# A change to a kernel

A Trainium2 kernel in raw Bass. Each change is traced through the code before it is run; then its result is given, and at the end why.

## The inputs

From the reference program:

~~~python
D_MODEL = 1024
BATCH = 1
SEQ = 512
DEPTH = 2
EPS = 1e-6
GRID_W = 64
D_MIX = D_MODEL
HEAD_DIM = 64
ATT_HEADS = (D_MIX // 2) // HEAD_DIM
ATT_KV_HEADS = 2
ATT_GROUP = ATT_HEADS // ATT_KV_HEADS
ATT_WIDTH = ATT_HEADS * HEAD_DIM
KV_WIDTH = ATT_KV_HEADS * HEAD_DIM
ATT_SCALE = HEAD_DIM ** -0.5
Q_BLOCK = 128
ROPE_THETA = 10000.0
ROPE_AXIS_DIM = HEAD_DIM // 2
HGRN_WIDTH = D_MIX // 4
HGRN_DK = 64
HGRN_DV = 64
HGRN_HEADS = HGRN_WIDTH // HGRN_DV
HGRN_CHUNK = 16
CONV_WIDTH = D_MIX - ATT_WIDTH - HGRN_WIDTH
CONV_KERNEL = 31
CONV_PAD = (CONV_KERNEL - 1) // 2
D_FF = 4 * D_MODEL
IN_COLS = ATT_WIDTH + 2 * KV_WIDTH + 5 * HGRN_WIDTH + 2 * CONV_WIDTH
ROT_DIM = HEAD_DIM // 4
ROPE_THETA_2 = 500000.0
NORM_EPS = 1e-6
NEG_INF = -1e30
NSA_HEADS = 8
NSA_GROUPS = 2
NSA_HPG = NSA_HEADS // NSA_GROUPS
CMP_LEN = 32
CMP_STRIDE = 16
CMP_HIDDEN = 256
SLC_LEN = 64
SLC_TOPN = 8
WINDOW = 256
SB_HEADS = 8
GLA_HEADS = 4
GLA_DK = 64
GLA_DV = 128
GLA_RANK = 16
GLA_TAU = 16.0
def setup_inputs(seed=0):
    out = dict(first_inputs(seed))
    for name, value in second_inputs(seed + 1).items():
        if name != "x":
            out[name + "_2"] = value
    return out
def setup_inputs(seed=0):
    import zlib
    import numpy as np
    out = dict(_drawn_inputs(seed))
    spreads = {}
    factors = {'q_norm': 8.0,
     'k_norm': 8.0,
     'conv_b': 3.014,
     'conv_ln_b': 5.975,
     'norm_mix_2': 4.705,
     'b_gate_2': 8.0,
     'nsa_cmp_pos_k_2': 8.0,
     'nsa_cmp_pos_v_2': 17.612,
     'nsa_cmp_wk1_2': 3.882,
     'nsa_cmp_wk2_2': 3.671,
     'gla_b_alpha_2': 4.363,
     'gla_norm_2': 8.0,
     'fox_b_f_2': 46.613,
     'norm_ff_2': 3.64,
     'norm_final_2': 7.995}
    for name, (base, spread) in spreads.items():
        noise = np.random.default_rng([zlib.crc32(name.encode()), seed]).standard_normal(out[name].shape)
        drawn = base * np.exp(spread * noise) if base else spread * noise
        out[name] = jnp.asarray(drawn.astype(out[name].dtype))
    for name, factor in factors.items():
        out[name] = (out[name] * factor).astype(out[name].dtype)
    return out
~~~

## The kernel

This version passes the check below. Parts that the changes do not touch are left out, as marked.

~~~python
from contextlib import ExitStack
import numpy as np
import concourse.bass as bass
from concourse import mybir
F32 = mybir.dt.float32
F32R = mybir.dt.float32r
BF16 = mybir.dt.bfloat16
I32 = mybir.dt.int32
U8 = mybir.dt.uint8
ALU = mybir.AluOpType
ACT = mybir.ActivationFunctionType
AX_X = mybir.AxisListType.X
P = 128
# ... lines 14 to 17 left out
DEPTH = 2
HD = 64
EPS = 1e-6
UNIT = 1024
WB = 3
# ... lines 23 to 41 left out
CONV_BEFORE = [max((b + 1 for b in range(i) if CONV_TAPS[b][1] == j), default=0) for i, (_, j) in enumerate(CONV_TAPS)]
FB = FF // D
SCALE = float(HD) ** -0.5
NEG = -1e30
SCRATCH = 2048
ALIGN = 128
BYTES = {F32: 4, F32R: 4, I32: 4, BF16: 2, U8: 1}
CONSTS = ["ident", "ones", "pair_ones", "rot1", "rot2", "neg_tri", "neg_ones",
          "causal_neg", "window_neg", "later_neg", "later_one"]
LEVELS = [64, 32, 16, 8, 4, 2, 1]
V1 = {}
_at = 0
for _name, _n in (("norm_mix", 8), ("norm_mlp", 8), ("q_norm", 1), ("k_norm", 1), ("lb_f0", 2), ("lb_f1", 2),
                  ("lb_b0", 2), ("lb_b1", 2), ("hgrn_norm", 2), ("conv_b", 2), ("ln_g", 2), ("ln_b", 2),
                  ("conv_w", 62)):
    V1[_name] = _at
    _at += _n
NV1 = _at
V2 = {}
_at = 0
for _name, _n in (("norm_mix", 8), ("norm_ff", 8), ("b_gate", 32), ("pe_k", 16), ("pe_v", 16), ("b_alpha", 2),
                  ("gla_norm", 1), ("fox_b", 1), ("final", 8)):
    V2[_name] = _at
    _at += _n
NV2 = _at
QUADS = 4
HALVES = 2
PRODUCTS = ("A11", "A12", "S1", "S4", "S2", "S3", "A22")
X_SLOT = dict(A11=0, A12=1, S1=2, S4=3, S2=0, S3=1, A22=2)
# ... lines 71 to 76 stand in the diff
PRODUCT_BANK = dict(A11=0, A12=2, S1=4, S4=4, S2=0, S3=0, A22=0)
# ... lines 78 to 85 stand in the diff
FF_GROUPS += [(f"up{FB - 1}", [(8, 1)] * 8), (f"down{FB - 1}", [(8, 1)] * 8)]
GROUPS1 = [("first_in", [(8, 1)] * 12), ("late_in", [(8, 1)] * 8), ("out", [(8, 1)] * 8)] + FF_GROUPS
ROTATED = (0, 1, 2, 3, 6, 8)
MIX = ([(8, 1)] * 4 + [(4, 2)] * 2) * 2
GROUPS2 = [("nsa_in", [(8, 1)] * 11), ("stick_in", [(8, 1)] * 12), ("mix0", MIX),
           ("gla_in", [(8, 1)] * 12), ("mix1", MIX), ("fox_in", [(8, 1)] * 12), ("mix2", MIX),
           ("gate3", [(8, 1)] * 8), ("mix3", [(4, 2)] * 4), ("out", [(8, 1)] * 8)] + FF_GROUPS
LAYERS = 2 * DEPTH
def plan_units():
    units, first_tile, first_mul, quads_at, n = [], {}, {}, {}, 0
    for layer in range(LAYERS):
        j = 0
        for group, shapes in GROUPS1 if layer < DEPTH else GROUPS2:
            first_tile[layer, group] = n
            if group.startswith("mul"):
                b = int(group[3:])
                first_mul[layer, b], quads_at[layer, b] = len(units), j
                units += [(layer, -1, group, nk, ntile, n) for nk, ntile in shapes]
                j += QUADS * HALVES
                continue
            for nk, ntile in shapes:
                units.append((layer, j, group, nk, ntile, n))
                n += ntile
                j += 1
    return units, first_tile, first_mul, quads_at
UNITS, FIRST_TILE, FIRST_MUL, QUADS_AT = plan_units()
def mul_of(u):
    layer, _, group, _, _, _ = UNITS[u]
    if not group.startswith("mul"):
        return None
    b = int(group[3:])
    return layer * (FB - 1) + b, u - FIRST_MUL[layer, b]
RANK = []
for _u in range(len(UNITS)):
    RANK.append((RANK[-1] if RANK else -1) + (mul_of(_u) is None))
BY_RANK = [u for u in range(len(UNITS)) if mul_of(u) is None]
def ranges(kind, qt):
    return {"full": (0, NT), "causal": (0, qt + 1), "window": (max(0, qt - 2), qt + 1), "fox": (0, qt + 1)}[kind]
def program(nc, given, out):
# ... lines 125 to 129 left out
    with ctx:
        used = {}
        def sb(name, shape, dt=F32, scope=ctx):
            used[name] = used.get(name, 0) + 1
# ... lines 134 to 148 left out
        quads = sb("quads", [P, QUADS, HALVES, UNIT])
        rstd = sb("rstd", [P, T])
        w_raw = sb("w_raw", [P, 2, UNIT])
        w_hi = sb("w_hi", [P, WB, UNIT], F32R)
        w_lo = sb("w_lo", [P, WB, UNIT], F32R)
# ... lines 154 to 178 left out
        hi_split, lo_split, lo_split_dve = sem("hi_split"), sem("lo_split"), sem("lo_split_dve")
        quad_loaded = [sem(f"quad_loaded{i}") for i in range(QUADS)]
        w_summed, mul_used = sem("w_summed"), sem("mul_used")
        mid_made, x_summed, x_high, x_low = sem("mid_made"), sem("x_summed"), sem("x_high"), sem("x_low")
        product_ready, product_taken = sem("product_ready"), sem("product_taken")
# ... lines 184 to 207 left out
        def link(eng, ins):
            s = dve_chain if eng is nc.vector else act_chain
            key = "dve" if eng is nc.vector else "act"
# ... lines 211 to 214 left out
        def up(s, n=1):
            total[s.num] = total.get(s.num, 0) + n
            return s
        def since(s):
            return begin.get(s.num, 0)
        def new_layer():
            begin.update(total)
        pe, act, dve, pool, sp = nc.tensor, nc.scalar, nc.vector, nc.gpsimd, nc.sync
# ... lines 223 to 226 left out
        def mul_raw(layer, name, half):
            if name in W_EXTRA:
                return extras[layer][:, W_EXTRA[name], half, :]
            return quads[:, W_QUAD[name], half, :]
        def split_hi(u):
            if u >= len(UNITS):
                return
            _, _, _, nk, ntile, _ = UNITS[u]
            if mul_of(u) is None:
                w, at = nk * ntile * P, RANK[u]
                act.wait_ge(w_loaded[at % 2], 16 * (at // 2 + 1))
                raw = w_raw[:, at % 2, 0:w]
            else:
                w, (g, m) = UNIT, mul_of(u)
                name, half = PRODUCTS[m // HALVES], m % HALVES
                if name in W_SUM:
                    act.wait_ge(w_summed, 4 * HALVES * g + W_SUM[name] + half + 1)
                else:
                    act.wait_ge(quad_loaded[W_QUAD[name]], 16 * HALVES * (g + 1))
                raw = mul_raw(UNITS[u][0], name, half)
            if u >= WB:
                before = mul_of(u - WB)
                if before is None:
                    n = UNITS[u - WB][5] + UNITS[u - WB][4] - 1
                    act.wait_ge(acc_ready[n % 2], n // 2 + 1)
                elif before[1] % HALVES == 0:
                    act.wait_ge(mul_used, len(PRODUCTS) * before[0] + before[1] // HALVES + 1)
                else:
                    act.wait_ge(product_ready, MULS * before[0] + before[1] + 1)
# ... lines 256 to 262 stand in the diff
        def split_lo_dve(u):
            _, _, _, nk, ntile, _ = UNITS[u]
            w = nk * ntile * P
            dve.wait_ge(hi_split, u + 1)
            if mul_of(u) is None:
                raw = w_raw[:, RANK[u] % 2, 0:w]
            else:
                m = mul_of(u)[1]
                w, raw = UNIT, mul_raw(UNITS[u][0], PRODUCTS[m // HALVES], m % HALVES)
            dve.tensor_tensor(w_lo[:, u % WB, 0:w], raw, w_hi[:, u % WB, 0:w], ALU.subtract)\
                .then_inc(lo_split_dve, 1)
        def load_unit(u):
            layer, j, _, nk, ntile, _ = UNITS[u]
            w, at = nk * ntile * P, RANK[u]
            if at >= 2:
                wait_lo(sp, BY_RANK[at - 2])
            sp.dma_start(w_raw[:, at % 2, 0:w], (w1_in if layer < DEPTH else w2_in)[layer % DEPTH, j, :, 0:w])\
                .then_inc(w_loaded[at % 2], 16)
# ... lines 281 to 287 stand in the diff
                n = FIRST_TILE[layer, "out"] + NK - 1
                sp.wait_ge(acc_ready[n % 2], n // 2 + 1)
            for half in range(HALVES):
                sp.dma_start(quads[:, q, half, :],
                             (w1_in if layer < DEPTH else w2_in)[layer % DEPTH, QUADS_AT[layer, b] + HALVES * q + half, :, :])\
                    .then_inc(quad_loaded[q], 16)
        def load_vec(layer):
            n = NV1 if layer < DEPTH else NV2
            sp.dma_start(vecs[layer % 2][:, 0:n], (vec1_in if layer < DEPTH else vec2_in)[layer % DEPTH])\
                .then_inc(vec_loaded, 16)
        def load_weights(layer):
            for u, unit in enumerate(UNITS):
                if unit[0] == layer and u >= 2 and mul_of(u) is None:
                    load_unit(u)
# ... lines 302 to 308 stand in the diff
        def split_lo(layer):
# ... lines 310 to 316 stand in the diff
        class Group:
            def __init__(self, layer, group, operands=None):
                self.operands = operands or (lambda nk: (hH, hL))
                self.tiles = [(u, t, x[5] + t) for u, x in enumerate(UNITS) if (x[0], x[2]) == (layer, group)
                              for t in range(x[4])]
                self.first = self.tiles[0][2]
                self.k = 0
            def some(self, tile, ks, ready, opens, closes):
                u, t, n = self.tiles[tile]
                _, _, _, nk, ntile, _ = UNITS[u]
                H, Lo = self.operands(nk)
                if opens:
                    wait_lo(pe, u)
                    if n >= 2:
                        pe.wait_ge(acc_free[n % 2], n // 2)
                for j, k in enumerate(ks):
                    ready(k)
                    c = k * ntile * P + t * P
                    wh, wl = w_hi[:, u % WB, c:c + P], w_lo[:, u % WB, c:c + P]
                    pe.matmul(acc[n % 2][:, :], wh, H[:, k, :], start=(opens and j == 0), stop=False)
                    pe.matmul(acc[n % 2][:, :], wl, H[:, k, :], start=False, stop=False)
                    last = pe.matmul(acc[n % 2][:, :], wh, Lo[:, k, :], start=False, stop=(closes and j == len(ks) - 1))
                if closes:
                    last.then_inc(acc_ready[n % 2], 1)
            def products(self, count=None, ready=None, sums=None):
                for _ in range(len(self.tiles) if count is None else min(count, len(self.tiles))):
                    self.part(NK, ready, sums)
                    ready = sums = None
            def part(self, count, ready=None, sums=None):
                if self.tiles:
                    u, t, n = self.tiles[0]
                    _, _, _, nk, ntile, _ = UNITS[u]
                    H, Lo = self.operands(nk)
# ... lines 350 to 353 left out
                    for k in range(self.k, min(nk, self.k + count)):
                        if ready:
                            ready(k)
                        c = k * ntile * P + t * P
# ... lines 358 to 360 left out
                        last = pe.matmul(acc[n % 2][:, :], wh, Lo[:, k, :], start=False, stop=(k == nk - 1))
# ... lines 362 to 364 left out
                    if self.k == nk:
# ... lines 366 to 368 left out
            def evacuate(self, take, count=None):
                for _ in range(len(self.tiles) if count is None else min(count, len(self.tiles))):
                    u, _, n = self.tiles.pop(0)
                    dve.wait_ge(acc_ready[n % 2], n // 2 + 1)
                    take(n - self.first, acc[n % 2], acc_free[n % 2], n // 2 + 1)
                    if u + 2 < len(UNITS) and by_dve(u + 2) and mul_of(u + 2) is None:
                        split_lo_dve(u + 2)
            def split_ahead(self, count=None):
                for _ in range(len(self.tiles) if count is None else min(count, len(self.tiles))):
# ... lines 378 to 386 left out
        def scale_act(r, gains, y, sq, added):
            for k in range(NK):
                i = NK * r + k
                added(k)
                if gains is not None:
# ... lines 392 to 416 left out
        def out_pe(layer, early, late, ready, out_tiles=None):
            begun = out_tiles is not None
            out_tiles = out_tiles or Group(layer, "out")
            for ks in (late,) if begun else (early, late):
                for tile in range(2):
                    out_tiles.some(tile, ks, ready, ks is early, ks is late)
# ... lines 423 to 430 left out
                act.wait_ge(acc_free[n % 2], n // 2 + 1)
            act.preload_act_table_set(LOG_EXP)
            scale_act(2 * layer + 1, gains, y, sq, added)
            rstd_act(2 * layer + 1)
        def add_and_scale(r, tiles, y, hi, lo, sq, scaled=True):
            for k in range(NK + 1):
                if k < NK:
                    tiles.evacuate(add_to_x, 1)
                if k:
                    if scaled:
                        scale_dve(r, y, hi, lo, k - 1)
                    if scaled or k < NK:
                        add_square(r, sq, k - 1)
        def out_dve(layer, y, hi, lo, sq):
            add_and_scale(2 * layer + 1, Group(layer, "out"), y, hi, lo, sq)
        def h_ready(r):
            return lambda k: pe.wait_ge(h_split, NK * r + k + 1)
        def split_dve(hi, lo, src):
            link(dve, dve.tensor_copy(hi, src))
            link(dve, dve.tensor_tensor(lo, src, hi, ALU.subtract))
        def product_bank(name, t):
            return B[PRODUCT_BANK[name] + t]
        def products_pe(g, layer, b, XH, XL):
            for i, name in enumerate(PRODUCTS):
                for half in range(HALVES):
                    pe.wait_ge(x_low, SPLITS * g + split_after(name, 2 * half + 1))
                    u = FIRST_MUL[layer, b] + HALVES * i + half
                    wait_lo(pe, u)
# ... lines 459 to 468 stand in the diff
                            wh, wl = w_hi[:, u % WB, kk * T:kk * T + T], w_lo[:, u % WB, kk * T:kk * T + T]
                            bank, ends = product_bank(name, t)[:, :], half == HALVES - 1 and kk == 1
                            pe.matmul(bank, xh, wh, start=(name in OPENS and k == 0), stop=False, skip_group_check=True)
                            pe.matmul(bank, xl, wh, start=False, stop=False, skip_group_check=True)
                            last = pe.matmul(bank, xh, wl, start=False, stop=ends, skip_group_check=True)
                        if half == HALVES - 1:
                            last.then_inc(product_ready, 1)
                        elif t == 1:
                            last.then_inc(mul_used, 1)
        def rows_back_pe(layer, k, rows):
            if k == 0:
                pe.wait_ge(product_taken, MULS * (layer + 1) * (FB - 1))
            if k >= 2:
                pe.wait_ge(rows_taken, NK * layer + k - 1)
            for t in range(NT):
                last = pe.transpose(B[1 + k % 2][:, t * P:(t + 1) * P], rows[:, t, k * P:(k + 1) * P], ident)
            last.then_inc(rows_turned, 1)
        def mlp_pe(layer, H2, L2, midH, midL, XH, XL, rows, sq, behind=None):
            r = 2 * layer + 1
            for b in range(FB):
                ups = Group(layer, f"up{b}", lambda nk: (H2, L2))
                if b < FB - 1:
                    ups.products(ready=h_ready(r) if b == 0 else None,
                                 sums=(lambda k: sum_squares(r, sq) if k == NK - 1 else None) if b == 0 else None)
                    products_pe(layer * (FB - 1) + b, layer, b, XH, XL)
                    continue
                for k in range(NK):
                    ups.products(1)
                    rows_back_pe(layer, k, rows)
                down = Group(layer, f"down{b}", lambda nk: (midH, midL))
                ready = lambda k: pe.wait_ge(mid_ready, since(mid_ready) + k + 1)
                if behind is None:
# ... lines 501 to 505 left out
        def parts_of(mid, spare):
            first, second = slice(0, T // 2), slice(T // 2, T)
            temp = spare[:, :, :].rearrange("p a (h t) -> p (a h) t", h=2)
            return dict(A11=mid[:, 0:4, first], A12=mid[:, 4:8, first], A21=mid[:, 0:4, second], A22=mid[:, 4:8, second],
                        S1=mid[:, 0:4, second], S2=mid[:, 0:4, first], S4=mid[:, 4:8, first], S3=temp)
        def high_act(g, name, parts, XH, pair=None):
            slot, ks = X_SLOT[name], slice(pair, pair + 1) if name in BY_PAIR else slice(0, 4)
            if name in ("A11", "A12"):
                act.wait_ge(mid_made, NK * g + 2 * pair + (1 if name == "A11" else 2))
            elif name == "A22":
# ... lines 516 to 518 left out
            before = [x for x in PRODUCTS[:PRODUCTS.index(name)] if X_SLOT[x] == slot]
            if before:
                act.wait_ge(product_ready, MULS * g + HALVES * (PRODUCTS.index(before[-1]) + 1))
            elif g and pair == 0:
                before = [x for x in PRODUCTS if X_SLOT[x] == slot]
                act.wait_ge(product_ready, MULS * (g - 1) + HALVES * (PRODUCTS.index(before[-1]) + 1))
            act.activation(XH[:, slot, ks, :], parts[name][:, ks, :], ACT.Copy).then_inc(x_high, 1)
        HIGH_AT = {2: "S2", 4: "S3", 6: "A22"}
        def mlp_act(layer, gains, y, sq, XH, mid, spare, side=None, last=None):
            parts = parts_of(mid, spare)
            for b in range(FB - 1):
                g = layer * (FB - 1) + b
                ups = Group(layer, f"up{b}")
                for k in range(NK):
# ... lines 533 to 537 left out
                    for name in (("A12", "S1", "S4") if k % 2 else ("A11",)):
# ... lines 539 to 541 left out
                for m in range(MULS):
# ... lines 543 to 548 left out
            if gains is not None:
# ... lines 550 to 558 left out
        def mlp_dve(layer, midH, midL, XH, XL, mid, rows, spare, y, sq, side=None):
# ... lines 560 to 565 left out
            def x_sum(g, name, pair, first, second, op):
                n, ks = 16 * g + 4 * pair + X_SUM[name], slice(pair, pair + 1)
                dve.wait_ge(mid_made, NK * g + 2 * pair + (1 if name == "S3" else 2))
                if n:
                    dve.wait_ge(x_summed, n)
                dve.tensor_tensor(parts[name][:, ks, :], parts[first][:, ks, :], parts[second][:, ks, :], op)\
                    .then_inc(x_summed, 1)
            def low(g, name, pair=None):
                ks = slice(pair, pair + 1) if name in BY_PAIR else slice(0, 4)
                dve.wait_ge(x_high, SPLITS * g + split_after(name, pair))
                dve.tensor_tensor(XL[:, X_SLOT[name], ks, :], parts[name][:, ks, :], XH[:, X_SLOT[name], ks, :], ALU.subtract)\
                    .then_inc(x_low, 1)
            def w_low(b, m):
                if by_dve(FIRST_MUL[layer, b] + m):
                    split_lo_dve(FIRST_MUL[layer, b] + m)
            def w_sum(g, b, name, half):
                n = 4 * HALVES * g + W_SUM[name] + half
                more = extras[layer]
                first, second, into = dict(
                    S1=(quads[:, 2, half, :], quads[:, 0, half, :], more[:, 0, half, :]),
                    S3=(quads[:, 3, half, :], quads[:, 2, half, :], quads[:, 2, half, :]),
                    S2=(quads[:, 3, half, :], more[:, 0, half, :], more[:, 1, half, :]),
                    A22=(quads[:, 1, half, :], more[:, 1, half, :], quads[:, 1, half, :]))[name]
                if name == "A22":
                    wait_lo(dve, FIRST_MUL[layer, b] + HALVES * PRODUCTS.index("A12") + half)
                elif name in W_EXTRA and b:
                    wait_lo(dve, FIRST_MUL[layer, b - 1] + HALVES * PRODUCTS.index(name) + half)
                for q in dict(S1=(0, 2), S3=(3,), S2=(), A22=(1,))[name]:
                    dve.wait_ge(quad_loaded[q], 16 * HALVES * (g + 1))
# ... lines 595 to 604 stand in the diff
                    into = rows[:, 2 * half + t, n * T:n * T + T]
                    dve.tensor_tensor(into, product_bank(name, t)[:, :], into, ALU.add).then_inc(product_taken, 1)
            for b in range(FB - 1):
                g = layer * (FB - 1) + b
                ups = Group(layer, f"up{b}")
                for k in range(NK):
                    ups.evacuate(part, 1)
# ... lines 612 to 617 stand in the diff
                    else:
                        x_sum(g, "S1", pair, "A21", "A22", ALU.add)
                        low(g, "A12", pair)
                        x_sum(g, "S2", pair, "S1", "A11", ALU.subtract)
                        x_sum(g, "S4", pair, "A12", "S2", ALU.subtract)
                        if k == NK - 1:
# ... lines 624 to 649 stand in the diff
                low(g, "A22")
                w_low(b, 12)
                take(g, "S3")
                w_low(b, 13)
                take(g, "A22")
            def hidden(i, a, free, value):
                r = mid[:, i % 2, :]
                dve.scalar_tensor_tensor(r, a[:, :], 0.0, rstd[:, :], ALU.max, ALU.mult).then_inc(up(free), 1)
                dve.wait_ge(free, value)
                link(dve, dve.tensor_tensor(r, r, r, ALU.mult))
                link(dve, dve.tensor_copy(midH[:, i, :], r))
                dve.tensor_tensor(midL[:, i, :], r, midH[:, i, :], ALU.subtract).then_inc(up(mid_ready), 1)
            ups = Group(layer, f"up{FB - 1}")
            for k in range(NK):
                ups.evacuate(hidden, 1)
                dve.wait_ge(rows_turned, NK * layer + k + 1)
                dve.tensor_tensor(xT[:, k, :], B[1 + k % 2][:, :], xT[:, k, :], ALU.add).then_inc(rows_taken, 1)
            down = Group(layer, f"down{FB - 1}")
            dve.wait_ge(rows_taken, NK * (layer + 1))
            add_and_scale(2 * layer + 2, down, y, hH, hL, sq, layer < LAYERS - 1)
        class PairAttention:
            def __init__(self, sems_of, passes, P_sb, PT_sb, stat, gate, fill, extra=None, take_output=None, p_scaled=None):
                (self.s_ready, self.max_ready, self.exp_done, self.p_normed, self.pt_turned, self.pt_ready, self.pv_done,
                 self.o_free) = sems_of
                self.passes, self.P, self.PT, self.stat, self.gate = passes, P_sb, PT_sb, stat, gate
                self.extra, self.take_output, self.p_scaled = extra, take_output, p_scaled
                self.parts = NK * fill
                self.n = NT * len(passes)
                self.score_banks, self.turn_banks, self.out_bank = B[0:3], B[3:5], B[5]
# ... lines 679 to 688 left out
            def turn_at(self, s, a):
                biases = 2 * min(s // NT + 2, len(self.passes)) if self.extra is not None else 0
# ... lines 691 to 694 left out
            def bias_due(self, slot):
                p = (slot + 2) // NT
                return p if self.extra is not None and (slot + 2) % NT == 0 and p < len(self.passes) else None
            def values_due(self, slot):
                return (slot - 3) // NT if slot >= 3 and (slot - 3) % NT == NT - 1 else None
            def pe(self, other=None, side=None):
                for slot in range(self.n + 3):
                    if slot < self.n:
                        self.pe_scores(slot)
                    if self.values_due(slot) is not None:
                        self.pe_values(self.values_due(slot))
                    if self.bias_due(slot) is not None:
# ... lines 707 to 747 left out
            def pe_turn(self, s):
                lo, hi, _ = self.span(s)
                for a in range(2):
# ... lines 751 to 753 left out
                    if self.p_scaled is None:
# ... lines 755 to 778 left out
            def act(self, other=None, side=None):
                for slot in range(self.n + 2):
# ... lines 781 to 783 left out
                    if self.bias_due(slot) is not None:
                        self.act_bias(self.bias_due(slot))
                    if self.p_scaled is not None and 1 <= slot <= self.n:
# ... lines 787 to 827 left out
            def dve(self, other=None, take=None, side=None):
                for slot in range(self.n + 4):
# ... lines 830 to 834 left out
                    if other:
                        other.evacuate(take, self.ended(slot - 1))
# ... lines 837 to 839 left out
                    if p is not None and self.passes[p]["closes"]:
                        dve.wait_ge(self.pv_done, since(self.pv_done) + 2 * NT * (p + 1))
                        self.take_output(self.passes[p]["pair"], self.out_bank, self.o_free)
                if other:
                    other.evacuate(take)
# ... lines 845 to 857 left out
            def dve_normalise(self, s):
# ... lines 859 to 861 left out
                if self.p_scaled is not None:
# ... lines 863 to 868 left out
                if self.gate is not None:
# ... lines 870 to 873 left out
        def make_passes(per_pair):
            return [dict(w, pair=t, opens=(j == 0), closes=(j == len(ps) - 1), first=w.get("first"))
# ... lines 876 to 892 left out
        class Recurrence:
# ... lines 894 to 940 left out
            def dve(self, run, q, ks, both, other=None, take=None, side=None):
                dve.tensor_scalar(self.refs[:, run, 0:self.dirs, 0:NT - 1], self.BB[run][:, :, P:T:P], -1.0, None, ALU.mult)\
                    .then_inc(up(refs_ready), 1)
                for s in range(self.n + 2):
# ... lines 945 to 971 left out
                    if s >= 2:
# ... lines 973 to 985 left out
                        else:
                            m = LEVELS.index(h) if h else len(LEVELS)
# ... lines 988 to 993 left out
                    for tick in self.ticks[s]:
                        if other and tick >= 1:
                            other.evacuate(take, self.ended(run, tick - 1))
# ... lines 997 to 1072 left out
        def load_start():
            scope = ExitStack()
            with scope:
# ... lines 1076 to 1078 left out
                def on_sync():
                    sp.dma_start(C[:, 0, :], consts_in[:, 0, :]).then_inc(consts_loaded, 16)
                    load_vec(0)
                    load_unit(0)
                    for half in range(2):
                        c = slice(half * D // 2, half * D // 2 + D // 2)
                        sp.dma_start(x_tok[:, :, c], x_in[0, :, c].rearrange("(t p) d -> p t d", p=P))\
                            .then_inc(x_loaded[half], 16)
                    load_unit(1)
                    sp.dma_start(C[:, 1:, :], consts_in[:, 1:, :]).then_inc(matrices_loaded, 16)
                    sp.dma_start(masks_f[:, :, :], masks_in).then_inc(masks_loaded, 16)
                    sp.dma_start(pos[:, :], pos_in[0:1, :].to_broadcast([P, T])).then_inc(pos_loaded, 16)
                    sp.dma_start(freq[:, :], freq_in).then_inc(pos_loaded, 16)
                    sp.dma_start(cosT[:, :], rope_in[0]).then_inc(rope_loaded, 16)
                    sp.dma_start(sinT[:, :], rope_in[1]).then_inc(rope_loaded, 16)
# ... lines 1094 to 1175 left out
        def next_gains(layer):
            if layer == LAYERS - 1:
                return None
            at = V1["norm_mix"] if layer + 1 < DEPTH else V2["norm_mix"]
            return vecs[(layer + 1) % 2][:, at:at + NK]
        def first_layer(layer):
# ... lines 1182 to 1184 left out
            with scope:
                with ExitStack() as mlp_scope:
# ... lines 1187 to 1195 left out
                    extras[layer] = sb("w_sums", [P, 2, HALVES, UNIT], F32, mlp_scope)
# ... lines 1197 to 1220 left out
                att = PairAttention(attention_sems[0], passes, A["P"], A["PT"], A["stat"], None, 0, take_output=split_pair,
                                    p_scaled=p_scaled)
# ... lines 1223 to 1228 left out
                def on_tensor():
                    first_in = Group(layer, "first_in")
                    first_in.products(1, h_ready(2 * layer))
                    sum_squares(2 * layer, pair)
                    first_in.products()
                    late_in = Group(layer, "late_in")
                    late_first = late_in.first
# ... lines 1236 to 1238 left out
                    def rope_pe(s):
# ... lines 1240 to 1242 left out
                        if s == 2:
                            for n in (first_in.first + 10, first_in.first + 11):
# ... lines 1245 to 1260 left out
                    def second_run(s):
                        if s == 1:
                            n = late_in.first + 5
# ... lines 1264 to 1272 left out
                    for r in range(2):
                        rec.pe(r, Z[:, 8 + r, :], both_keys[:, r, :], late_in, second_run if r else rope_pe)
# ... lines 1275 to 1321 left out
                def on_scalar():
                    rstd_act(2 * layer)
                    def rates_act(i):
                        r, d = i // 2, i % 2
                        f, t = Z[:, forget_at[d] + r, :], 3 * (i % 2)
                        n = FIRST_TILE[layer, "first_in"] + 4 + i
# ... lines 1328 to 1339 left out
                    first_in = Group(layer, "first_in")
                    for i in range(12):
                        first_in.split_ahead(1)
# ... lines 1343 to 1351 left out
                    def norm_act(s):
                        if s == 3:
                            turn_act([v_tok[1], v_tok[2]], 0, FIRST_TURN_BANKS)
                        for t in range(5):
                            if s == rec.end_of(0, t) + 2:
                                n = FIRST_TILE[layer, "late_in"] + t
# ... lines 1358 to 1383 left out
                    late_in = Group(layer, "late_in")
                    rec.act(0, late_in, norm_act)
                    rec.act(1, late_in, first_square)
                    for r in range(2):
                        n = FIRST_TILE[layer, "late_in"] + 6 + r
# ... lines 1389 to 1413 left out
                def on_vector():
# ... lines 1415 to 1418 left out
                    def to_Z(first):
                        def take(i, a, free, value):
                            dve.tensor_tensor(Z[:, first + i, :], a[:, :], rstd[:, :], ALU.mult).then_inc(up(free), 1)
                        return take
# ... lines 1423 to 1461 left out
                    first_in = Group(layer, "first_in")
                    done = 0
                    for i in range(12):
                        first_in.evacuate(first_to_Z, 1)
# ... lines 1466 to 1473 left out
                        conv_taps(done, done + CONV_EARLY.get(i, 0))
                        done += CONV_EARLY.get(i, 0)
# ... lines 1476 to 1492 left out
                    late_in = Group(layer, "late_in")
                    for r in range(2):
                        dve.wait_ge(key_ready, since(key_ready) + 2 * r + 2)
                        rec.dve(r, Z[:, 8 + r, :], [Z[:, forget_at[d] + r, :] for d in range(2)], both_keys[:, r, :],
                                late_in, late_to_Z, take_first if r else rope_dve)
# ... lines 1498 to 1561 left out
        def second_layer(layer):
# ... lines 1563 to 1565 left out
            with scope:
                with ExitStack() as s2:
# ... lines 1568 to 1575 left out
                    extras[layer] = sb("w_sums2", [P, 2, HALVES, UNIT], F32, s2)
# ... lines 1577 to 1708 left out
                def end_sync():
                    for i, t in enumerate((1, 0, 2, 3)):
                        if t:
                            sp.wait_ge(out_normed, t)
                        else:
                            sp.wait_ge(out_normed_act, 1)
                        sp.dma_start(out[0, t * P:(t + 1) * P, :], x_tok[:, t, :]).then_inc(stored, 16)
                    sp.wait_ge(stored, 16 * NT)
                def operands(nk):
                    return (hH, hL) if nk == NK else (yH, yL)
                def on_tensor():
                    nsa_in = Group(layer, "nsa_in")
                    for i in range(11):
# ... lines 1722 to 1724 left out
                        if i - 1 in ROTATED:
                            n, tile = ROTATED.index(i - 1), nsa_in.first + i - 1
# ... lines 1727 to 1886 left out
                def on_scalar():
                    rstd_act(2 * layer)
                    for kv in range(2):
                        act.dma_start(cw1[kv].rearrange("p j c -> p (j c)"),
                                      cmpw_in[layer - DEPTH, kv]).then_inc(up(cmp_loaded, 16), 16)
                        act.dma_start(cw2[kv].rearrange("p m c -> p (m c)"),
                                      cmpw2_in[layer - DEPTH, kv]).then_inc(up(cmp_loaded, 16), 16)
# ... lines 1894 to 1953 left out
                    act.dma_start(alpha[32:48, :], alpha_in[layer - DEPTH]).then_inc(up(alpha_loaded, 16), 16)
# ... lines 1955 to 2024 left out
                def on_vector():
                    dve.wait_ge(vec_loaded, 16 * (layer + 1))
                    dve.wait_ge(rstd_ready, 2 * layer + 1)
                    def take_to(tile, scaled=0):
                        def take(i, a, free, value):
                            if i < scaled:
                                ins = dve.scalar_tensor_tensor(tile(i), a[:, :], SCALE, rstd[:, :], ALU.mult, ALU.mult)
                            else:
                                ins = dve.tensor_tensor(tile(i), a[:, :], rstd[:, :], ALU.mult)
                            ins.then_inc(up(free), 1)
                        return take
# ... lines 2036 to 2038 left out
                    for i in range(11):
                        nsa_in.evacuate(take_to(lambda i: Z0[:, i, :] if i < 10 else small[:, :], 4), 1)
                        if i - 1 in ROTATED:
                            dve.wait_ge(z_rotated, since(z_rotated) + ROTATED.index(i - 1) + 1)
# ... lines 2043 to 2104 left out
                    def mix(branch, amid=None, late=None):
                        def take(t, a, free, value):
                            i, half = t % 4, t // 8
                            n, f = NK * branch + 4 * half + i, 4 * half + i
                            if t % 8 < 4:
                                if half:
                                    dve.wait_ge(branch_mixed, since(branch_mixed) + NK * branch + 4)
                                dve.tensor_tensor(sig[:, i, :], a[:, :], rstd[:, :], ALU.mult).then_inc(up(free), 1)
                                dve.wait_ge(free, value)
                                dve.drain().then_inc(up(gate_scaled), 1)
                                return
                            dve.wait_ge(gate_opened, since(gate_opened) + n + 1)
                            add_branch(branch, f, sig[:, i, :], a, free, value)
                        tiles = Group(layer, f"mix{branch}")
                        tiles.evacuate(take, 4)
                        if amid:
                            amid()
                        tiles.evacuate(take, 10)
                        for i in range(2):
                            if late:
                                late(i)
                            tiles.evacuate(take, 1)
# ... lines 2127 to 2236 left out
        for layer in range(DEPTH):
            first_layer(layer)
        for layer in range(DEPTH, LAYERS):
# ... lines 2240 to 2248 left out
    for name, half, width, n in (("rot1", 16, 32, HD), ("rot2", 8, 16, 16)):
# ... lines 2250 to 2282 left out
def tiles(w, nk, cols):
    return w.reshape(w.shape[0], nk, P, cols).transpose(0, 2, 1, 3).reshape(w.shape[0], P, nk * cols)
# ... lines 2285 to 2290 left out
def quarters(w):
    half = D // 2
    rows = w.reshape(w.shape[0], NK // 2, 2, P, D).swapaxes(1, 2).reshape(w.shape)
    return [tiles(rows[:, k * half + i * half // 2:k * half + (i + 1) * half // 2, n * half:n * half + half], 2, half)
            for k, n in ((0, 0), (1, 0), (0, 1), (1, 1)) for i in range(HALVES)]
# ... lines 2296 to 2322 left out
def kernel(x, w_in, w_out, norm_mix, norm_mlp, q_norm, k_norm, hgrn_lb_fwd, hgrn_lb_bwd, hgrn_norm, conv_w, conv_b,
# ... lines 2324 to 2330 left out
    lb_f = np.broadcast_to(a(hgrn_lb_fwd).reshape(1, 1, -1), (DEPTH, 1, 2 * 256)).reshape(DEPTH, -1)
    lb_b = np.broadcast_to(a(hgrn_lb_bwd).reshape(1, 1, -1), (DEPTH, 1, 2 * 256)).reshape(DEPTH, -1)
    vec1 = np.concatenate([columns(v) for v in (
        a(norm_mix), a(norm_mlp), both(q_norm), both(k_norm), lb_f, lb_b, a(hgrn_norm), a(conv_b), a(conv_ln_g),
        a(conv_ln_b), a(conv_w).reshape(DEPTH, -1))], axis=2)
    fox_b = np.zeros((DEPTH, P), np.float32)
    fox_b[:, 64:72] = a(fox_b_f_2)
    final = np.broadcast_to(a(norm_final_2)[None], (DEPTH, D))
    vec2 = np.concatenate([columns(v) for v in (
        a(norm_mix_2), a(norm_ff_2), a(b_gate_2), a(nsa_cmp_pos_k_2).reshape(DEPTH, -1),
        a(nsa_cmp_pos_v_2).reshape(DEPTH, -1), a(gla_b_alpha_2), a(gla_norm_2), fox_b, final)], axis=2)
# ... lines 2342 to 2359 left out
~~~

## The check

Each version is built for the chip and then run in the instruction-level simulator with its race detector on. The run must end, and the outputs must be finite and agree with the reference within bounds. A version can fail by a data race, a semaphore race, a deadlock, NaN or inf, wrong values, a read of memory that it has not written, or a refusal by the build. The simulator fills memory that was never written with NaN and refuses most reads of bytes that still belong to an earlier tile.

## Change 1, to the kernel above

~~~diff
--- before.py
+++ after.py
@@ -71,6 +71,7 @@
 W_QUAD = dict(A11=0, A12=1, S4=3, S3=2, A22=1)
 W_EXTRA = dict(S1=0, S2=1)
 W_SUM = dict(S1=0, S3=2, S2=4, A22=6)
+W_SUM_AT = {2: (("S1", 0), ("S1", 1)), 3: (("S3", 0),), 4: (("S3", 1), ("S2", 0)), 6: (("S2", 1),)}
 X_SUM = dict(S3=0, S1=1, S2=2, S4=3)
 BY_PAIR = ("A11", "A12", "S1", "S4")
 SPLITS = 4 * len(BY_PAIR) + 3
@@ -78,8 +79,10 @@
 OPENS = ("A11", "A12", "S1")
 PRODUCT_TO = dict(A11=(0, 0), A12=(0, 0), S1=(1, 1), S4=(0, 1), S2=(0, 1), S3=(1, 1), A22=(1, 0))
 MULS = HALVES * len(PRODUCTS)
-def taken_after(name):
-    return HALVES * (PRODUCTS.index(name) + 1)
+TAKEN = [("A11", 0), ("A11", 1), ("A12", 0), ("S1", 0), ("A12", 1), ("S1", 1)]
+TAKEN += [(name, t) for name in ("S4", "S2", "S3", "A22") for t in range(2)]
+def taken_after(name, t):
+    return TAKEN.index((name, t)) + 1
 def split_after(name, pair):
     return 4 * pair + BY_PAIR.index(name) + 1 if name in BY_PAIR else 16 + ("S2", "S3", "A22").index(name) + 1
 FF_GROUPS = [g for b in range(FB - 1) for g in ((f"up{b}", [(8, 1)] * 8), (f"mul{b}", [(2, 0)] * MULS))]
@@ -256,7 +259,9 @@
             act.activation(w_hi[:, u % WB, 0:w], raw, ACT.Copy).then_inc(hi_split, 1)
         def by_dve(u):
             layer, j, group, _, _, _ = UNITS[u]
-            return mul_of(u) is not None or (layer < DEPTH and j >= 2 and group in ("first_in", "late_in"))
+            if mul_of(u) is not None:
+                return mul_of(u)[1] % HALVES == 0
+            return (layer < DEPTH and j >= 2 and group in ("first_in", "late_in"))
         def wait_lo(eng, u):
             mine = by_dve(u)
             eng.wait_ge(lo_split_dve if mine else lo_split, sum(by_dve(x) == mine for x in range(u + 1)))
@@ -281,7 +286,8 @@
         def load_quad(layer, b, q):
             if b:
                 before, g = FIRST_MUL[layer, b - 1], layer * (FB - 1) + b - 1
-                wait_lo(sp, before + {0: 1, 3: 7, 2: 11, 1: 13}[q])
+                for half in range(HALVES):
+                    wait_lo(sp, before + {0: 0, 3: 6, 2: 10, 1: 12}[q] + half)
                 if q in (0, 3):
                     sp.wait_ge(w_summed, 4 * HALVES * g + (2 if q == 0 else 6))
             elif q == 0:
@@ -302,7 +308,7 @@
                     for b in range(FB - 1):
                         if unit[2] == f"up{b}":
                             at = unit[5] - FIRST_TILE[layer, f"up{b}"]
-                            for q in ({1: (0, 3, 2, 1)} if b else {3: (0,), 4: (2,), 5: (3,), 6: (1,)}).get(at, ()):
+                            for q in ({1: (0, 3, 2, 1)} if b else {3: (0, 2), 4: (3,), 5: (1,)}).get(at, ()):
                                 load_quad(layer, b, q)
                 if unit[0:2] == (layer, 12) and layer + 1 < LAYERS:
                     load_vec(layer + 1)
@@ -310,7 +316,11 @@
             for u, (of, _, _, nk, ntile, _) in enumerate(UNITS):
                 if of != layer or by_dve(u):
                     continue
-                w, raw = nk * ntile * P, w_raw[:, RANK[u] % 2, 0:nk * ntile * P]
+                if mul_of(u) is None:
+                    w, raw = nk * ntile * P, w_raw[:, RANK[u] % 2, 0:nk * ntile * P]
+                else:
+                    m = mul_of(u)[1]
+                    w, raw = UNIT, mul_raw(of, PRODUCTS[m // HALVES], m % HALVES)
                 pool.wait_ge(hi_split, u + 1)
                 pool.tensor_tensor(w_lo[:, u % WB, 0:w], raw, w_hi[:, u % WB, 0:w], ALU.subtract)\
                     .then_inc(lo_split, 1)
@@ -459,10 +469,10 @@
                     for t in range(2):
                         if half == 0 and name not in OPENS:
                             before = [x for x in PRODUCTS[:i] if PRODUCT_BANK[x] == PRODUCT_BANK[name]][-1]
-                            pe.wait_ge(product_taken, MULS * g + taken_after(before) - 1 + t)
+                            pe.wait_ge(product_taken, MULS * g + taken_after(before, t))
                         elif half == 0 and g:
                             before = [x for x in PRODUCTS if PRODUCT_BANK[x] == PRODUCT_BANK[name]][-1]
-                            pe.wait_ge(product_taken, MULS * (g - 1) + taken_after(before) - 1 + t)
+                            pe.wait_ge(product_taken, MULS * (g - 1) + taken_after(before, t))
                         for kk in range(2):
                             k, c = 2 * half + kk, slice(t * P, t * P + P)
                             xh, xl = XH[:, X_SLOT[name], k, c], XL[:, X_SLOT[name], k, c]
@@ -595,10 +605,10 @@
                 if n:
                     dve.wait_ge(w_summed, n)
                 dve.tensor_tensor(into, first, second, ALU.subtract).then_inc(w_summed, 1)
-            def take(g, name):
+            def take(g, name, ts=(0, 1)):
                 half, n = PRODUCT_TO[name]
-                for t in range(2):
-                    at = MULS * g + taken_after(name) - 2 + t
+                for t in ts:
+                    at = MULS * g + taken_after(name, t) - 1
                     dve.wait_ge(product_ready, MULS * g + HALVES * PRODUCTS.index(name) + t + 1)
                     if at:
                         dve.wait_ge(product_taken, at)
@@ -612,6 +622,8 @@
                     pair = k // 2
                     if side and k == 2:
                         side((0, 1, 5)[b])
+                    for name, half in W_SUM_AT.get(k, ()):
+                        w_sum(g, b, name, half)
                     if k % 2 == 0:
                         x_sum(g, "S3", pair, "A11", "A21", ALU.subtract)
                         low(g, "A11", pair)
@@ -624,26 +636,25 @@
                             w_low(b, 2)
                         low(g, "S1", pair)
                         low(g, "S4", pair)
-                    for name, half in {4: (("S1", 0),), 5: (("S1", 1), ("S3", 0)), 6: (("S3", 1), ("S2", 0))}.get(k, ()):
-                        w_sum(g, b, name, half)
                     if k in (5, 6):
                         w_low(b, k - 5)
                 w_low(b, 3)
-                w_sum(g, b, "S2", 1)
                 take(g, "A11")
                 w_low(b, 4)
                 low(g, "S2")
                 w_low(b, 5)
                 w_sum(g, b, "A22", 0)
                 w_low(b, 6)
-                take(g, "A12")
-                take(g, "S1")
+                take(g, "A12", (0,))
+                take(g, "S1", (0,))
+                take(g, "A12", (1,))
+                take(g, "S1", (1,))
                 w_low(b, 7)
                 low(g, "S3")
                 w_low(b, 8)
-                w_sum(g, b, "A22", 1)
                 w_low(b, 9)
                 take(g, "S4")
+                w_sum(g, b, "A22", 1)
                 w_low(b, 10)
                 take(g, "S2")
                 w_low(b, 11)
~~~

### Trace

1. Hunks in order.
   - `W_SUM_AT` is a new table of the loop trip k at which each S1, S3 and S2 weight sum is issued.
   - `TAKEN` and `taken_after(name, t)` renumber `product_taken` per (product, t).
   - `by_dve`: even mul units stay on `dve`, odd ones go to `pool`. This touches `lo_split`, `lo_split_dve`, `w_lo`.
   - `load_quad` waits on both halves.
   - `load_weights` issues quads 2, 3 and 1 earlier for b = 0.
   - `split_lo` on `pool` gets a mul branch that reads `quads` and `extras`.
   - `products_pe` uses the new count.
   - `take` gains `ts`.
   - `mlp_dve`: sums move earlier, the A12 and S1 takes interleave, and `w_sum(A22, 1)` comes after `take(S4)`.

2. Numbering. `PRODUCTS` gives m: A11 0,1; A12 2,3; S1 4,5; S4 6,7; S2 8,9; S3 10,11; A22 12,13. `TAKEN` gives A11 1,2; A12 t0 3; S1 t0 4; A12 t1 5; S1 t1 6; S4 7,8; S2 9,10; S3 11,12; A22 13,14, and MULS is 14. The calls run `take A11`, `A12 (0,)`, `S1 (0,)`, `A12 (1,)`, `S1 (1,)`, S4, S2, S3, A22: the same order. Each take waits `product_taken` for `taken_after - 1`, so every count names one set of finished takes.

3. Could a take wait for something the tensor engine withholds? `A12 t0` waits `product_ready` 14g+3, `S1 t0` 14g+5, `A12 t1` 14g+4, `S1 t1` 14g+6. S1 writes banks 4,5 and A12 banks 2,3, so S1 does not need A12 taken in the same g. S4 (bank 4, t0) waits taken 14g+4, then t1 waits 14g+6; both come before `take(g, "S4")`. In the next g, A12 waits 14(g-1)+3 and +5, and S1 waits for S4's 7 and 8. While S4 t0 fills bank 4, the vector engine may read bank 3: a different bank, and the S1 t0 read of bank 4 is counted as done. The row updates into `rows[:, t, 0:T]` keep A11 before A12 through the chained wait. Those banks are safe.

4. Do `lo` counts still match? `wait_lo` counts units of the same engine up to u. `w_low` calls go m = 0 (k=5), 2 (k=7), 4, 6, 8, 10, 12 on the vector engine; the calls for odd m do nothing. `split_lo` walks `UNITS` in order, so the pool does up0..up7, then 1,3,...,13, then the next up. Every unit is split exactly once and in order.

5. Does a new pool write to `w_lo[:, u % WB]` meet a reader or the other engine's write? Slot u%3 was used by u-3, which is of the other parity and engine within a mul group. The pool waits `hi_split` u+1. The scalar engine made that increment after waiting on `mul_used` (u-3 an even half) or `product_ready` (odd half), and the tensor engine had waited `wait_lo(pe, u-3)`. Take m=3: u-3 is m=0, and `mul_used` 7g+1 comes from the last matmul of half 0. For m=4: u-3 is m=1, and `product_ready` is 14g+2. For m=0 and 2, u-3 is up5 and up7, covered by `acc_ready`. Ordered throughout. The operands are float32 and float32r in SBUF, which is legal for GpSimd; no PSUM operand is added, which the Trainium skill's PSUM page would forbid.

6. Are the raw bytes held long enough now that two engines read them? `quads[0]` is overwritten after lo 0 and lo 1, both waited separately, plus `w_summed` 8g+2. Quad 3 waits lo 6,7 and 8g+6; quad 2 waits lo 10,11; quad 1 waits lo 12,13. One wait on the last half would no longer cover both engines; `for half in range(HALVES)` supplies both. In `w_sum`, A22 half 1 waits lo of m=3, now a pool count, before replacing quad 1 in place. S1 and S2 of the next b wait per half on the previous b's lo 4,5 and 8,9.

7. Sum order. `W_SUM` numbers: S1 0,1; S3 2,3; S2 4,5; A22 6,7. Trips: k=2 issues 0,1; k=3 issues 2; k=4 issues 3,4; k=6 issues 5; then 6 and, after `take(S4)`, 7. This is ascending, and each waits `w_summed` n, so S3's in-place write of quad 2 follows S1's read, and S2 sees a complete `more[:, 0]`. Reusing `more[:, 1]` in the next b follows A22's reads for the same reason.

8. Deadlock at the earlier sums, b = 0? At k=2 the vector engine waits for quads 0 and 2, issued after `load_unit` of up3. That load waits lo of up1, and up2 is already evacuated, so lo up1 is done. Quad 0 also waits on the last `out` tile's `acc_ready`, already past; quad 2 follows it on the same issuing queue, so it is issued after that wait. At k=3 quad 3 follows up4's load, which waits lo up2: done. Quad 1 follows up5's load, before mul m=2 needs it. Each wait is for 32(g+1), the full count of both half loads, as the Trainium skill's DMA page requires.

9. For b ≥ 1, the quads are issued beside up tile 1 and need lo up to 13 of the previous mul. At k=2 tile up2 has been evacuated; its load was issued later on the same queue, so all four quads have been issued. No circle forms.

10. Later deadlock candidates. `w_low(6)` needs hi 6, which needs `product_ready` 14g+4 (A12), which needs lo 3 from the pool, itself behind hi 3 and mul 0 only. `w_low(8)` needs S1 ready (6); `w_low(10)` needs S4 ready (8), whose S1 takes precede it. The late A22 half 1 feeds hi 13, which needs `mul_used` of m=10 anyway; hi 12 needs only sum 6. `take A22` needs lo 13 from the pool. All progress.

11. Left out: the body of `mlp_act`'s loops, three lines of `high_act`, and where `split_lo` is called. `extras[layer]` is set near the top of each layer scope. Nothing printed calls `taken_after` with one argument.

12. Weighing. No fault was found in the printed lines. The riskiest new access is the pool's read of `quads` and `extras` against the next quad load; the two-half `wait_lo` in `load_quad` closes it for quads and the per-half wait in `w_sum` for extras. The forecast is that the version passes.

Verdict before the run: it passes the check (chance of passing: 90 in 100).

### Result

The version passed the check. It also gave the right result on a Trainium2 chip.

## Why change 1 passed

A near version failed with a data race:

~~~text
RaceCondition: Single-core race (core 0)
WRITE(quads_1) without proper synchronization with prior op READ(quads_1) which is DVE instruction #406, but this WRITE is only synchronized with DVE instructions through #404. The current op is SDMA packets on HWDGE queue of SP (qSPDynamicHW) engines 0,1,2,3,4,5,6,7,8,9,10,11,12,13,14,15 (#57 on engine 0).
Prior Instruction I-5494 : DVE TensorTensor wait:S[hi_split]>=37 out=[dt.float32r@w_lo_1_set:[[3072, 128], [1, 1024]]] in=[dt.float32@quads_1_set:[[8192, 128], [1, 1024]], dt.float32r@w_hi_1_set:[[3072, 128], [1, 1024]]] op=AluOpType.subtract  update:S[lo_split_dve]++1
[cut]
~~~

From that version to this one (the hunks that bear on the fault; 7 others are left out):

~~~diff
--- before.py
+++ after.py
@@ -284,5 +287,6 @@
             if b:
                 before, g = FIRST_MUL[layer, b - 1], layer * (FB - 1) + b - 1
-                wait_lo(sp, before + {0: 1, 3: 7, 2: 11, 1: 13}[q])
+                for half in range(HALVES):
+                    wait_lo(sp, before + {0: 0, 3: 6, 2: 10, 1: 12}[q] + half)
                 if q in (0, 3):
                     sp.wait_ge(w_summed, 4 * HALVES * g + (2 if q == 0 else 6))
@@ -631,10 +637,7 @@
                         low(g, "S1", pair)
                         low(g, "S4", pair)
-                    for name, half in {4: (("S1", 0),), 5: (("S1", 1), ("S3", 0)), 6: (("S3", 1), ("S2", 0))}.get(k, ()):
-                        w_sum(g, b, name, half)
                     if k in (5, 6):
                         w_low(b, k - 5)
                 w_low(b, 3)
-                w_sum(g, b, "S2", 1)
                 take(g, "A11")
                 w_low(b, 4)
~~~

The change puts even mul units on `dve` and odd ones on `pool`, so one quad's two halves are now read by two engines. The riskiest place is the next block's load over `quads`. In the kernel before the change, one wait on the last half, `{0: 1, 3: 7, 2: 11, 1: 13}[q]`, was enough: `dve` split every mul unit, and its running count for the second half implied the first.

The near version already counts by parity but keeps that single wait. Its message names a DVE subtract with `hi_split` >= 37, so u = 36. 12 + 8 + 8 + 8 units precede `mul0`, so this is m = 0, quad 0, half 0. The quad 0 load waited on u = 37, which is a `pool` count in `lo_split`. Its only DVE wait of that block was `w_summed` at 2, the S1 sums. At k = 5 that version issues the S1 half 1 sum, the S3 half 0 sum, then `w_low(b, 0)`. This fits "only synchronized with DVE instructions through #404" and a reader at #406; that #404 is the S1 sum is likely.

In the passing version `for half in range(HALVES)` waits on both units, one per engine. The rule comes from the code and the message: a count on one engine's semaphore says nothing about the other engine's reads unless the first engine had waited for them.

The trace in hindsight. Step 6 decided it: "One wait on the last half would no longer cover both engines" is exactly the near version's fault, and it names the line that closes it. Two statements in step 10 are false. "itself behind hi 3 and mul 0 only": hi 3 also waits `quad_loaded[1]` at 32(g+1). "hi 12 needs only sum 6": m = 12 also waits on m = 9, `product_ready` 14g+10. Neither wait makes a cycle. The other counts hold when recounted, among them `product_taken` 1 to 14 and `w_summed` order 0 to 7. The pass settles, for this checker, the deadlock doubts of steps 8 to 10; the separate chip run gave the right result.

To carry over. When work on one buffer is divided between two engines by parity, recheck every overwrite that waited on the last piece alone: it must now be ordered after both engines' pieces, for example by a wait on each engine's count, or on a later count of one engine that had itself waited for the other's piece.
